# A change to a kernel

A Trainium2 kernel in Tile. Each change is traced through the code before it is run; then its result is given, and at the end why.

## The inputs

From the reference program:

~~~python
D_MODEL = 2048
BATCH = 1
SEQ = 256
DEPTH = 1
HEAD_DIM = 128
N_ATTN_HEADS = 8
ATTN_WIDTH = N_ATTN_HEADS * HEAD_DIM
CONV_CHANNELS = D_MODEL - ATTN_WIDTH
CONV_GROUPS = 8
MIX_WIDTH = ATTN_WIDTH + CONV_CHANNELS
IN_COLS = 3 * ATTN_WIDTH + 2 * CONV_CHANNELS
MOBA_BLOCK = 256
MOBA_TOPK = 3
Q_CHUNK = 64
CONV_WIDTH = 31
D_FF = 4 * D_MODEL
RMS_EPS = 1e-6
LN_EPS = 1e-5
kernel_name = 'hybrid_moba_conformer_layer'
_drawn_inputs = setup_inputs
def setup_inputs(seed: int = 0) -> dict:
    key = jax.random.key(seed)
    ks = jax.random.split(key, 14)
    f32 = jnp.float32
    def nrm(k, shape, scale):
        return jax.random.normal(k, shape, f32) * scale
    def gain(k, shape):
        return 1.0 + 0.02 * jax.random.normal(k, shape, f32)
    return {
        'x': nrm(ks[0], (BATCH, SEQ, D_MODEL), 1.0),
        'g_mix_pre': gain(ks[1], (DEPTH, D_MODEL)),
        'w_in': nrm(ks[2], (DEPTH, D_MODEL, IN_COLS), D_MODEL ** -0.5),
        'b_glu': nrm(ks[3], (DEPTH, 2 * CONV_CHANNELS), 0.02),
        'w_dw': nrm(ks[4], (DEPTH, CONV_WIDTH, CONV_CHANNELS), CONV_WIDTH ** -0.5),
        'b_dw': nrm(ks[5], (DEPTH, CONV_CHANNELS), 0.02),
        'ln_conv_g': gain(ks[6], (DEPTH, CONV_CHANNELS)),
        'ln_conv_b': nrm(ks[7], (DEPTH, CONV_CHANNELS), 0.02),
        'w_out': nrm(ks[8], (DEPTH, MIX_WIDTH, D_MODEL), MIX_WIDTH ** -0.5),
        'g_mix_post': gain(ks[9], (DEPTH, D_MODEL)),
        'g_ffn_pre': gain(ks[10], (DEPTH, D_MODEL)),
        'w_ff1': nrm(ks[11], (DEPTH, D_MODEL, D_FF), D_MODEL ** -0.5),
        'w_ff2': nrm(ks[12], (DEPTH, D_FF, D_MODEL), D_FF ** -0.5),
        'g_ffn_post': gain(ks[13], (DEPTH, D_MODEL)),
    }
def setup_inputs(seed=0):
    import zlib
    import numpy as np
    out = dict(_drawn_inputs(seed))
    spreads = {}
    factors = {'g_mix_pre': 3.007,
     'b_glu': 3.7,
     'ln_conv_g': 12.554,
     'ln_conv_b': 13.633,
     'g_mix_post': 3.733,
     'g_ffn_pre': 13.565,
     'g_ffn_post': 17.232,
     'b_dw': 5.899}
    for name, (base, spread) in spreads.items():
        noise = np.random.default_rng([zlib.crc32(name.encode()), seed]).standard_normal(out[name].shape)
        drawn = base * np.exp(spread * noise) if base else spread * noise
        out[name] = __import__('jax').numpy.asarray(drawn.astype(out[name].dtype))
    for name, factor in factors.items():
        out[name] = (out[name] * factor).astype(out[name].dtype)
    return out
~~~

## The kernel

This version passes the check below.

~~~python
from collections import deque
from contextlib import ExitStack
from functools import partial
import concourse.bass as bass
import concourse.tile as tile
from concourse import mybir
from concourse.masks import make_identity
from concourse._compat import with_exitstack
F32 = mybir.dt.float32
F32R = mybir.dt.float32r
BF16 = mybir.dt.bfloat16
AF = mybir.ActivationFunctionType
ALU = mybir.AluOpType
AX = mybir.AxisListType
P = 128
S = 256
NT = S // P
D = 2048
KD = D // P
AW = 1024
NH = 8
HD = 128
CC = 1024
GC = CC // P
CW = 31
PAD = CW - 1
FF = 8192
G = 512
CH = 1024
RMS_EPS = 1e-6
LN_EPS = 1e-5
MASKED = -1e36
@with_exitstack
def tile_hybrid_layer(
    ctx: ExitStack,
    tc: tile.TileContext,
    x: bass.AP,
    xt: bass.AP,
    vecs: bass.AP,
    weights: bass.AP,
    g_mix_post: bass.AP,
    g_ffn_post: bass.AP,
    out: bass.AP,
):
    nc = tc.nc
    x2, out2 = x[0], out[0]
    const = ctx.enter_context(tc.tile_pool(name="const", bufs=1))
    wpool = ctx.enter_context(tc.tile_pool(name="wpool", bufs=1))
    apool = ctx.enter_context(tc.tile_pool(name="apool", bufs=1))
    stat = ctx.enter_context(tc.tile_pool(name="stat", bufs=2))
    pmain = ctx.enter_context(tc.tile_pool(name="pmain", bufs=2, space=bass.MemoryType.PSUM))
    paux = ctx.enter_context(tc.tile_pool(name="paux", bufs=4, space=bass.MemoryType.PSUM))
    ones = const.tile([P, P], F32, name="ones")
    nc.vector.memset(ones, 1.0)
    eps4 = const.tile([P, 1], F32, name="eps4")
    nc.vector.memset(eps4, 4.0 * RMS_EPS)
    warm = const.tile([P, 1], F32, name="warm")
    nc.scalar.activation(warm, eps4, AF.Sigmoid)
    ph2 = None
    def aux(name):
        return paux.tile([P, G], F32, tag="aux", name=name)
    for _ in range(WARM):
        nc.tensor.matmul(aux("warm")[:, :P], ones, ones, start=True, stop=True)
    def acc():
        return pmain.tile([P, 2, G], F32, tag="mm", name="mm")
    due = {}
    fillers = {"vector": deque(), "gpsimd": deque()}
    clock = [0]
    def later(n, fn, *args):
        due.setdefault(clock[0] + n, deque()).append((fn, args))
    def tick():
        clock[0] += 1
        for fn, args in due.pop(clock[0], ()):
            fn(*args)
        for name, f in fillers.items():
            for _ in range(min(RATE[name], len(f))):
                f.popleft()()
    low_engine = [nc.vector]
    words = [0]
    def load_w(nk, width):
        n = nk * width
        chunk, at = divmod(words[0], CH)
        words[0] += n
        def view(t):
            return t[:, :n].rearrange("p (k c) -> p k c", k=nk)
        raw = wpool.tile([P, CH], F32, tag="raw", name="raw", bufs=RAW_BUFS)
        tc.keep_in_program_order(nc.sync.dma_start(raw[:, :n], weights[chunk, :, at:at + n]))
        hi = wpool.tile([P, CH], F32R, tag="whi", name="whi", bufs=SPLIT_BUFS)
        lo = wpool.tile([P, CH], F32R, tag="wlo", name="wlo", bufs=SPLIT_BUFS)
        nc.scalar.activation(hi[:, :n], raw[:, :n], AF.Copy)
        low_engine[0].tensor_sub(lo[:, :n], raw[:, :n], hi[:, :n].bitcast(F32))
        return view(hi), view(lo)
    def mm_rows(ps, a, ak, t, wh, wl, nk, first, last, pin=False):
        tok = slice(t * P, (t + 1) * P)
        for j in range(nk):
            h, l = a[:, ak + j, 0, tok], a[:, ak + j, 1, tok]
            m = nc.tensor.matmul(ps, h, wh[:, j, :], start=first and j == 0, stop=False)
            if pin and j == 0:
                tc.keep_in_program_order(m)
            nc.tensor.matmul(ps, h, wl[:, j, :], start=False, stop=False)
            nc.tensor.matmul(ps, l, wh[:, j, :], start=False, stop=last and j == nk - 1)
    def group_rows(a, ak0, nk, stagger=0, on_first=None, during=(), on_half=None):
        ps = acc()
        pt = [ps[:, t, :] for t in range(NT)]
        if on_half:
            pt[1] = [aux("half")[:, :S] for _ in range(2)]
        elif stagger:
            pt[1] = acc()[:, 1, :]
        def second(half, ak, wh, wl, first, last):
            cs = slice(half * S, (half + 1) * S)
            mm_rows(pt[1][half], a, ak, 1, wh[:, :, cs], wl[:, :, cs], 2, first, last)
        held = []
        for k in range(0, nk, 2):
            wh, wl = load_w(2, G)
            first, last = k == 0, k == nk - 2
            mm_rows(pt[0], a, ak0 + k, 0, wh, wl, 2, first, last)
            if k >= nk - 2 * stagger:
                held.append((ak0 + k, wh, wl, first, last))
            elif on_half:
                for half in range(2):
                    second(half, ak0 + k, wh, wl, first, last)
            else:
                mm_rows(pt[1], a, ak0 + k, 1, wh, wl, 2, first, last)
            if not (last and held):
                tick()
        if held:
            on_first(pt[0])
        if on_half:
            for half in range(2):
                for args in held:
                    second(half, *args)
                on_half(half, pt[1][half])
        elif held:
            for n, (ak, wh, wl, first, last) in enumerate(held):
                mm_rows(pt[1], a, ak, 1, wh, wl, 2, first, last, pin=True)
                if n < len(during):
                    during[n]()
                tick()
        return pt[1] if stagger else ps
    def mm_cols(ps, a, ak, wh, wl, nk, first, last, tok=slice(0, S), low=True, pin=False):
        for j in range(nk):
            for b in range(2):
                o = ps[:, b, :].rearrange("p (h s) -> p h s", h=2)
                cs = slice(b * P, (b + 1) * P)
                st, en = first and j == 0, last and j == nk - 1
                def with_low():
                    if low:
                        nc.tensor.matmul(o[:, 0, :], wl[:, j, cs], a[:, ak + j, 0, :],
                                         start=False, stop=False)
                if en:
                    with_low()
                m = nc.tensor.matmul(o[:, :, tok], wh[:, j, cs], a[:, ak + j, :, tok], start=st, stop=en)
                if pin and j == 0 and b == 0:
                    tc.keep_in_program_order(m)
                if not en:
                    with_low()
    def group_cols(a):
        ps = acc()
        for c in range(KD // 4):
            mm_cols(ps, a, 4 * c, *load_w(4, 2 * P), 4, c == 0, c == KD // 4 - 1)
            tick()
        return ps
    def first_cols(a, during, done):
        ps, held = (acc(), acc()), []
        per = KD // 4
        for n in range(2 * per):
            g, c = divmod(n, per)
            args = (ps[g], a, 4 * c, *load_w(4, 2 * P), 4, c == 0, c == per - 1)
            if n < len(during):
                mm_cols(*args[:-1], False, tok=slice(0, P), low=False)
                during[n]()
                held.append(args)
            if n < len(during) - 1:
                continue
            for args in (held if n < len(during) else (args,)):
                if n < len(during):
                    mm_cols(*args[:-2], False, args[-1], tok=slice(P, S), pin=True)
                else:
                    mm_cols(*args)
                if args[0] is ps[0] and args[-1]:
                    done(ps[0])
                tick()
        return ps[1]
    def merged(pool, ps):
        tb = pool.tile([P, 2, S], F32, tag="tb", name="tb", bufs=2)
        nc.scalar.activation(tb, ps[:, :, S:], AF.Copy)
        z = pool.tile([P, 2, S], F32, tag="z", name="z", bufs=4 if pool is ph2 else 2)
        nc.vector.tensor_add(z, ps[:, :, :S], tb)
        return z
    def over(a, n):
        return a[:, None, :].to_broadcast([P, n, S])
    def rsqrt_row(ss, prev4, name):
        v4 = stat.tile([P, 1], F32, name=f"v4_{name}")
        nc.vector.tensor_scalar(v4, ss, -4.0 / D, prev4, op0=ALU.mult, op1=ALU.subtract)
        y = stat.tile([P, 1], F32, name=f"y_{name}")
        nc.scalar.activation(y, ss, AF.Sqrt, scale=4.0 / D, bias=prev4)
        nc.vector.reciprocal(y, y)
        t = stat.tile([P, 1], F32, name=f"t_{name}")
        nc.vector.tensor_scalar(t, v4, y, y, op0=ALU.mult, op1=ALU.mult)
        r = stat.tile([P, 1], F32, name=f"r_{name}")
        nc.vector.tensor_scalar(r, t, 3.0, y, op0=ALU.add, op1=ALU.mult)
        return r
    def sums_before(cols, n, name):
        s = stat.tile([P, 1], F32, name=f"sb_{name}")
        nc.vector.reduce_sum(s, cols[:, :n], axis=AX.X)
        p4 = stat.tile([P, 1], F32, name=f"p4_{name}")
        nc.vector.tensor_scalar(p4, s, 4.0 / D, 4.0 * RMS_EPS, op0=ALU.mult, op1=ALU.add)
        return p4
    def square_sum(dst, src):
        junk = stat.tile([P, G], BF16, name="junk", bufs=1)
        nc.scalar.activation(junk[:, :src.shape[-1]], src, AF.Square, accum_out=dst)
    def token_rows(rs, dst):
        p = aux("prow")
        for t in range(NT):
            nc.tensor.transpose(p[:, t * P:(t + 1) * P], rs[t].to_broadcast([P, P]), ident)
        nc.vector.tensor_copy(dst, p[:, :S])
    cols = const.tile([P, NVEC], F32, name="cols")
    ident = const.tile([P, P], F32, name="ident")
    make_identity(nc, ident)
    def col(name, j):
        return cols[:, VEC_AT[name] + j:VEC_AT[name] + j + 1]
    def tap_col(g, k):
        return col("taps", g * CW + k)
    last_hi = [None]
    def high(dst, kb, src, gain, tok):
        last_hi[0] = nc.scalar.activation(dst[:, kb, 0, tok], src, AF.Copy, scale=gain)
    def low(dst, kb, src, gain, tok):
        nc.vector.scalar_tensor_tensor(dst[:, kb, 1, tok], src, gain,
                                       dst[:, kb, 0, tok].bitcast(F32),
                                       op0=ALU.mult, op1=ALU.subtract)
    def halves(dst, kb, src, gain, tok=slice(0, S)):
        high(dst, kb, src, gain, tok)
        low(dst, kb, src, gain, tok)
    xa = apool.tile([P, KD, 2, S], F32R, tag="a", name="xa")
    p1 = ExitStack()
    ph1 = p1.enter_context(tc.tile_pool(name="ph1", bufs=1))
    def x_piece(k0, nk):
        at, to = KD + k0 * S if k0 else 0, KD + (k0 + nk) * S
        tc.keep_in_program_order(nc.sync.dma_start(xraw[:, at:to], xt[:, at:to]))
        v = xraw[:, to - nk * S:to].rearrange("p (k s) -> p k s", k=nk)
        for j in range(nk):
            halves(xa, k0 + j, v[:, j, :], xraw[:, k0 + j:k0 + j + 1])
        sq = ph1.tile([P, 4, S], F32, tag=("v", "pT")[k0 // 4 % 2], name="xsq", bufs=2)
        nc.gpsimd.tensor_mul(sq[:, :nk, :], v, v)
        n = nk
        while n > 1:
            n //= 2
            nc.gpsimd.tensor_add(sq[:, :n, :], sq[:, :n, :], sq[:, n:2 * n, :])
        if k0:
            nc.gpsimd.tensor_add(totx, totx, sq[:, 0, :])
        else:
            nc.gpsimd.tensor_copy(totx, sq[:, 0, :])
    ma = ph1.tile([P, KD, 2, S], F32R, name="ma")
    Rx = const.tile([P, S], F32, name="Rx")
    Rq = const.tile([P, S], F32, name="Rq")
    r_x = []
    def lnt(name):
        return ph1.tile([P, S], F32, tag="lnt", name=name, bufs=4)
    totx = lnt("totx")
    def x_columns():
        p = aux("pss")
        for t in range(NT):
            nc.tensor.matmul(p[:, t:t + 1], totx[:, t * P:(t + 1) * P], ones[:, :1], start=True, stop=True)
        for t in range(NT):
            ss = stat.tile([P, 1], F32, name="ssx")
            nc.vector.tensor_copy(ss, p[:, t:t + 1])
            r_x.append(rsqrt_row(ss, eps4, f"x{t}"))
        later(1, x_rows)
    def x_rows():
        token_rows(r_x, Rx)
        nc.vector.tensor_scalar_mul(Rq, Rx, HD ** -0.5)
    dist = const.tile([P, 3 * P], F32, name="dist")
    def distances():
        for n, at in ((1, 0), (2, P)):
            tc.keep_in_program_order(
                nc.gpsimd.iota(dist[:, at:at + n * P], pattern=[[1, n * P]], base=-at,
                               channel_multiplier=-1, allow_small_or_imprecise_dtypes=True))
        dmask = ph1.tile([P, 3 * P], F32, tag="sc", name="dmask", bufs=2)
        nc.gpsimd.tensor_scalar(dmask, dist, 0.0, MASKED, op0=ALU.is_gt, op1=ALU.mult)
        nc.gpsimd.tensor_add(dist, dist, dmask)
    def first_groups():
        ps = (acc(), acc())
        k = 0
        for nk in FIRST:
            x_piece(k, nk)
            args = (k, nk, k == 0, k + nk == KD)
            for g in range(2):
                wh, wl = load_w(nk, 2 * P)
                mm_cols(ps[g], xa, k, wh, wl, nk, k == 0, k + nk == KD)
                tick()
                if g == 0 and k + nk == KD:
                    zg = merged(ph1, ps[0])
            k += nk
        return zg, merged(ph1, ps[1])
    def tap_work(g):
        def src(k):
            return hpad[:, g, k:k + S]
        def tap(k):
            nc.vector.scalar_tensor_tensor(y[:, g, :], src(k), tap_col(g, k), y[:, g, :],
                                           op0=ALU.mult, op1=ALU.add)
        def tap_2(k):
            t = ph1.tile([P, S], F32, name="tp", bufs=3)
            nc.scalar.activation(t, src(k), AF.Copy, scale=tap_col(g, k))
            nc.gpsimd.tensor_add(y[:, g, :], y[:, g, :], t)
        def first():
            nc.scalar.activation(y[:, g, :], src(0), AF.Identity, scale=tap_col(g, 0),
                                 bias=col("bdw", g))
        name, fn = ("gpsimd", tap_2) if g in POOL_TAPS else ("vector", tap)
        first()
        fillers[name].extend(partial(fn, k) for k in range(1, CW))
    def gate_out(z, g, sig):
        nc.gpsimd.tensor_mul(z, z, over(Rx, 2))
        for b in range(2):
            nc.scalar.activation(sig[:, b, :], z[:, b, :], AF.Sigmoid, bias=col("bglu", GC + g + b))
    def value_out(z, g, sig):
        nc.gpsimd.tensor_mul(z, z, over(Rx, 2))
        for b in range(2):
            nc.vector.scalar_tensor_tensor(hpad[:, g + b, PAD:], z[:, b, :], col("bglu", g + b),
                                           sig[:, b, :], op0=ALU.add, op1=ALU.mult)
            tap_work(g + b)
    def glu(zg, zv, g):
        sig = ph1.tile([P, 2, S], F32, tag="sig", name="sig")
        gate_out(zg, g, sig)
        value_out(zv, g, sig)
    xraw = apool.tile([P, GC * (2 * S + PAD)], F32, tag="yx", name="xraw")
    zg, zv = first_groups()
    tc.keep_in_program_order(nc.sync.dma_start(cols, vecs))
    later(2, x_columns)
    distances()
    yx = apool.tile([P, GC * (2 * S + PAD)], F32, tag="yx", name="yx")
    hpad = yx[:, :GC * (S + PAD)].rearrange("p (g s) -> p g s", g=GC)
    y = yx[:, GC * (S + PAD):].rearrange("p (g s) -> p g s", g=GC)
    nc.gpsimd.memset(hpad[:, :, :PAD], 0.0)
    later(4, glu, zg, zv, 0)
    for i in range(1, 4):
        sig = ph1.tile([P, 2, S], F32, tag="sig", name="sig")
        gate_out(merged(ph1, group_cols(xa)), 2 * i, sig)
        value_out(merged(ph1, group_cols(xa)), 2 * i, sig)
    def head_cols(ps, R, tag):
        z = merged(ph1, ps)
        tt = ph1.tile([P, 2, S], F32, tag=tag, name=tag)
        nc.gpsimd.tensor_mul(tt, z, over(R, 2))
        return tt
    def scores(pair, qT, kT, pT):
        sc = ph1.tile([P, 2, 3 * P], F32, tag="sc", name="sc", bufs=2)
        mx = stat.tile([P, 2, 2], F32, name="mx")
        sm = stat.tile([P, 2, 2], F32, name="sm")
        for h in range(2):
            p = aux("psc")
            nc.tensor.matmul(p[:, :P], qT[:, h, :P], kT[:, h, :P], start=True, stop=True)
            nc.tensor.matmul(p[:, P:3 * P], qT[:, h, P:], kT[:, h, :], start=True, stop=True)
            slope = 2.0 ** (-8.0 * (2 * pair + h + 1) / NH)
            nc.vector.scalar_tensor_tensor(sc[:, h, :], dist, slope, p[:, :3 * P],
                                           op0=ALU.mult, op1=ALU.add)
        nc.vector.reduce_max(mx[:, :, 0], sc[:, :, :P], axis=AX.X)
        nc.vector.reduce_max(mx[:, :, 1], sc[:, :, P:], axis=AX.X)
        nc.vector.tensor_scalar_mul(mx, mx, -1.0)
        parts = [(h, t, sc[:, h, :P] if t == 0 else sc[:, h, P:]) for h in range(2) for t in range(NT)]
        for h, t, s in parts:
            nc.scalar.activation(s, s, AF.Exp, bias=mx[:, h, t:t + 1], accum_out=sm[:, h, t:t + 1])
        nc.vector.reciprocal(sm, sm)
        for h, t, s in parts:
            nc.vector.tensor_scalar_mul(s, s, sm[:, h, t:t + 1])
        later(3, weights_t, sc, pT)
    def weights_t(sc, pT):
        for h in range(2):
            p = aux("ppt")
            for j in range(3):
                nc.tensor.transpose(p[:, j * P:(j + 1) * P], sc[:, h, j * P:(j + 1) * P], ident)
            nc.scalar.activation(pT[:, h, :], p[:, :3 * P], AF.Copy)
    def split(dst, kb, n, src):
        hi = dst[:, kb:kb + n, 0, :]
        nc.scalar.activation(hi, src, AF.Copy)
        nc.vector.tensor_sub(dst[:, kb:kb + n, 1, :], src, hi.bitcast(F32))
    def values(half, pTs, v):
        for b in range(2):
            p = aux("pav").rearrange("p (j s) -> p j s", j=2)
            for j in range(2):
                h = 2 * b + j
                hs = slice(h * HD, (h + 1) * HD)
                nc.tensor.matmul(p[:, j, :], v[:, 0, hs], pTs[b][:, j, :2 * P], start=True, stop=False)
                nc.tensor.matmul(p[:, j, P:], v[:, 1, hs], pTs[b][:, j, 2 * P:], start=False, stop=True)
            split(ma, 4 * half + 2 * b, 2, p)
    def channel_mean(src, name):
        tot = lnt(f"tot_{name}")
        nc.vector.reduce_sum(tot, src.rearrange("p g s -> p s g"), axis=AX.X)
        p = aux(f"pm_{name}")
        nc.tensor.matmul(p[:, :S], ones, tot, start=True, stop=True)
        return p[:, :S]
    ysq = hpad[:, :, :S]
    def ln_1():
        mu = lnt("mu")
        nc.vector.tensor_scalar_mul(mu, channel_mean(y, "mu"), 1.0 / CC)
        nc.vector.tensor_sub(y, y, over(mu, GC))
        nc.scalar.activation(ysq, y, AF.Square)
    def ln_2():
        var = channel_mean(ysq, "var")
        v1 = lnt("v1")
        nc.vector.tensor_scalar(v1, var, 1.0 / CC, LN_EPS, op0=ALU.mult, op1=ALU.add)
        rs = lnt("rs")
        nc.scalar.activation(rs, v1, AF.Sqrt)
        nc.vector.reciprocal(rs, rs)
        tn = lnt("tn")
        nc.vector.tensor_mul(tn, rs, rs)
        nc.vector.tensor_mul(tn, tn, v1)
        nc.vector.tensor_scalar(tn, tn, -0.5, 1.5, op0=ALU.mult, op1=ALU.add)
        nc.vector.tensor_mul(rs, rs, tn)
        nc.vector.tensor_mul(y, y, over(rs, GC))
        for g in range(GC):
            last = nc.scalar.activation(ysq[:, g, :], y[:, g, :], AF.Silu,
                                        bias=col("lnb", g), scale=col("lng", g))
        with tc.issue_after(last.ins):
            nc.scalar.activation(warm, eps4, AF.Sqrt)
        for b in range(4):
            split(ma, GC + 2 * b, 2, ysq[:, 2 * b:2 * b + 2, :])
    def ln_when_ready():
        if any(fillers.values()):
            later(1, ln_when_ready)
        else:
            ln_1()
            later(4, ln_2)
    for half in range(2):
        pTs = []
        for b in range(2):
            qT = head_cols(group_cols(xa), Rq, "qT")
            kT = head_cols(group_cols(xa), Rx, "kT")
            pT = ph1.tile([P, 2, 3 * P], F32, tag="pT", name="pT", bufs=2)
            pTs.append(pT)
            later(3, scores, 2 * half + b, qT, kT, pT)
        if half:
            later(1, ln_when_ready)
        ps = group_rows(xa, 0, KD)
        v = ph1.tile([P, NT, G], F32, tag="v", name="v", bufs=2)
        for t in range(NT):
            nc.scalar.activation(v[:, t, :], ps[:, t, :], AF.Copy, scale=r_x[t])
        later(1, values, half, pTs, v)
    gains = [ph1.tile([P, G], F32, tag=tag, name="gains") for tag in ("qT", "kT", "sig")]
    gains.append(ph1.tile([P, G], F32, tag="z", name="gains", bufs=2))
    for n in range(4):
        nc.gpsimd.dma_start(gains[n], g_mix_post[:, n * G:(n + 1) * G].to_broadcast([P, G]))
    part = []
    for c in range(3):
        ps = group_rows(ma, 0, NH)
        pc = ph1.tile([P, NT, G], F32, tag="v" if c < 2 else "pT", name="part", bufs=2)
        nc.scalar.activation(pc, ps, AF.Copy)
        part.append(pc)
    mg = ph1.tile([P, NT, G], F32, tag="pT", name="mg", bufs=2)
    xs = apool.tile([P, NT, D], F32, tag="yx", name="xs")
    nc.gpsimd.dma_start(xs, x2.rearrange("(t p) d -> p t d", p=P))
    ssq = [stat.tile([P, 4], F32, name=f"ssq{t}") for t in range(NT)]
    for c in range(3):
        ps = group_rows(ma, NH, GC)
        pc = part[c]
        nc.vector.tensor_add(pc, ps, pc)
        for t in range(NT):
            square_sum(ssq[t][:, c:c + 1], pc[:, t, :])
            nc.gpsimd.tensor_mul(pc[:, t, :], pc[:, t, :], gains[c])
    part.append(mg)
    p4m = [None] * NT
    ha = apool.tile([P, KD, 2, S], F32R, tag="a", name="ha")
    r_f = [None] * NT
    def mix_scale(t, ps):
        square_sum(ssq[t][:, 3:4], ps)
        r = rsqrt_row(ssq[t][:, 3:4], p4m[t], f"m{t}")
        for c in range(3):
            hidden(t, r, c)
        tc.keep_in_program_order(nc.vector.tensor_mul(mg[:, t, :], ps, gains[3]))
        hidden(t, r, 3)
    def hidden(t, r, c):
        hs = xs[:, t, c * G:(c + 1) * G]
        nc.vector.scalar_tensor_tensor(hs, part[c][:, t, :], r, hs, op0=ALU.mult, op1=ALU.add)
    def hidden_t(t, c):
        tok = slice(t * P, (t + 1) * P)
        pt = aux("pt")
        blocks = [(kb, pt[:, j * P:(j + 1) * P], col("gffn", kb))
                  for j, kb in enumerate(range(4 * c, 4 * c + 4))]
        for kb, src, gain in blocks:
            nc.tensor.transpose(src, xs[:, t, kb * P:(kb + 1) * P], ident)
        for kb, src, gain in blocks:
            high(ha, kb, src, gain, tok)
        for kb, src, gain in blocks:
            low(ha, kb, src, gain, tok)
    def hidden_scale(t):
        ss = stat.tile([P, 4], F32, name="ssh")
        with tc.issue_after(last_hi[0].ins):
            for c in range(4):
                square_sum(ss[:, c:c + 1], xs[:, t, c * G:(c + 1) * G])
        tot = stat.tile([P, 1], F32, name="toth")
        nc.vector.reduce_sum(tot, ss, axis=AX.X)
        r_f[t] = rsqrt_row(tot, eps4, f"h{t}")
    def before_last():
        for t in range(NT):
            p4m[t] = sums_before(ssq[t], 3, f"m{t}")
    later(2, before_last)
    def turned(t, *cs):
        return lambda: [hidden_t(t, c) for c in cs]
    ps1 = group_rows(ma, 0, KD, stagger=HOLD, on_first=lambda ps: mix_scale(0, ps),
                     during=[turned(0, *cs) for cs in TURN_FIRST])
    with tc.high_priority():
        mix_scale(1, ps1)
    Rf = const.tile([P, S], F32, name="Rf")
    NQ = 4
    QF = FF // NQ
    KQ = QF // P
    ssf = [stat.tile([P, 5], F32, name=f"ssf{t}") for t in range(NT)]
    p4f = [None] * NT
    def relu_squared(z, ua, kb):
        t = ph2.tile([P, 2, S], F32, name="rl", bufs=2)
        nc.vector.scalar_tensor_tensor(t, z, 0.0, over(Rf, 2), op0=ALU.max, op1=ALU.mult)
        nc.scalar.activation(ua[:, kb:kb + 2, 0, :], t, AF.Square)
        nc.gpsimd.tensor_mul(t, t, t)
        nc.vector.tensor_sub(ua[:, kb:kb + 2, 1, :], t, ua[:, kb:kb + 2, 0, :].bitcast(F32))
    low_engine[0] = nc.gpsimd
    clock_1 = clock[0]
    later(5, hidden_scale, 0)
    later(6, hidden_scale, 1)
    later(8, token_rows, r_f, Rf)
    ps_first = []
    def first_done(ps):
        nonlocal ph2, gbc_ffn, fp
        p1.close()
        ph2 = ctx.enter_context(tc.tile_pool(name="ph2", bufs=1))
        gbc_ffn = ph2.tile([P, D], F32, name="gbc_ffn")
        nc.gpsimd.dma_start(gbc_ffn, g_ffn_post.to_broadcast([P, D]))
        fp = ph2.tile([P, NT, D], F32, name="fp")
        ps_first.append(merged(ph2, ps))
    gbc_ffn = fp = None
    ps_b = first_cols(ha, [turned(1, *cs) for cs in TURN_SECOND], first_done)
    ps_first.append(merged(ph2, ps_b))
    low_engine[0] = nc.vector
    def out_part(t, ps, at, n, i):
        fc = fp[:, t, at:at + n]
        nc.vector.tensor_add(fc, ps, fc)
        square_sum(ssf[t][:, i:i + 1], fc)
        nc.gpsimd.tensor_mul(fc, fc, gbc_ffn[:, at:at + n])
    def out_scale(t, i):
        r = rsqrt_row(ssf[t][:, i:i + 1], p4f[t], f"f{t}")
        for a, b in OUT:
            cs = slice(a, b)
            nc.vector.scalar_tensor_tensor(fp[:, t, cs], fp[:, t, cs], r, xs[:, t, cs],
                                           op0=ALU.mult, op1=ALU.add)
            nc.sync.dma_start(out2[t * P:(t + 1) * P, cs], fp[:, t, cs])
    def before_out(t, n):
        p4f[t] = sums_before(ssf[t], n, f"f{t}")
    def out_first(ps):
        out_part(0, ps, 3 * G, G, 3)
        out_scale(0, 3)
    def out_half(half, ps):
        out_part(1, ps, 3 * G + half * S, S, 3 + half)
        if half:
            out_scale(1, 4)
        else:
            before_out(1, 4)
    for q in range(NQ):
        ua = ph2.tile([P, KQ, 2, S], F32R, tag="ua", name="ua")
        for c in range(QF // (2 * P)):
            if q or c > 2:
                relu_squared(merged(ph2, group_cols(ha)), ua, 2 * c)
                continue
            z = ps_first[c] if c < 2 else merged(ph2, group_cols(ha))
            later(max(1, clock_1 + AFTER_SCALE[c] - clock[0]), relu_squared, z, ua, 2 * c)
        for c in range(4):
            end = q == NQ - 1
            fc = fp[:, :, c * G:(c + 1) * G]
            if end and c == 3:
                later(1, before_out, 0, 3)
                group_rows(ua, 0, KQ, stagger=HOLD, on_first=out_first, on_half=out_half)
                continue
            ps = group_rows(ua, 0, KQ)
            if q == 0:
                nc.scalar.activation(fc, ps, AF.Copy)
                continue
            nc.vector.tensor_add(fc, ps, fc)
            if end:
                for t in range(NT):
                    square_sum(ssf[t][:, c:c + 1], fc[:, t, :])
                    nc.gpsimd.tensor_mul(fc[:, t, :], fc[:, t, :], gbc_ffn[:, c * G:(c + 1) * G])
WARM = 6
RAW_BUFS = 4
SPLIT_BUFS = 7
FIRST = (1, 1, 2, 2, 2, 2, 2, 2, 2)
RATE = {"vector": 3, "gpsimd": 2}
POOL_TAPS = (1, 3, 5)
HOLD = 6
TURN_FIRST = ((), (0,), (1,), (2,), (3,))
TURN_SECOND = ((), (), (), (0,), (1,), (2, 3))
AFTER_SCALE = (9, 10, 13)
OUT = ((0, 256), (256, 512), (512, 1024), (1024, 1536), (1536, 1792), (1792, 2048))
_VECS = (("gffn", KD), ("bglu", 2 * GC), ("bdw", GC), ("lng", GC), ("lnb", GC),
         ("taps", GC * CW))
VEC_AT = {n: sum(c for _, c in _VECS[:i]) for i, (n, _) in enumerate(_VECS)}
NVEC = sum(c for _, c in _VECS)
def _layout(i):
    import numpy as np
    def block(w, k0, nk, c0, width):
        n = CH // width
        b = w[k0 * P:(k0 + nk) * P, c0:c0 + width].reshape(nk // n, n, P, width)
        return b.transpose(0, 2, 1, 3).reshape(nk // n, P, CH)
    w_in, w_out, w_ff1, w_ff2 = (np.asarray(i[n])[0] for n in ("w_in", "w_out", "w_ff1", "w_ff2"))
    W = 2 * P
    b = []
    cs = [slice(3 * AW + s * CC, 3 * AW + s * CC + W) for s in (1, 0)]
    at, first = 0, []
    for nk in FIRST:
        for c in cs:
            rows = w_in[at * P:(at + nk) * P, c].reshape(nk, P, W)
            first.append(rows.transpose(1, 0, 2).reshape(P, nk * W))
        at += nk
    b.append(np.concatenate(first, axis=1).reshape(P, -1, CH).transpose(1, 0, 2))
    for g in range(1, 4):
        b += [block(w_in, 0, KD, 3 * AW + CC + g * W, W), block(w_in, 0, KD, 3 * AW + g * W, W)]
    for h in range(2):
        for p in range(2):
            b += [block(w_in, 0, KD, s * AW + h * G + p * W, W) for s in range(2)]
        b.append(block(w_in, 0, KD, 2 * AW + h * G, G))
    b += [block(w_out, k0, NH, c * G, G) for k0 in (0, NH) for c in range(3)]
    b.append(block(w_out, 0, KD, 3 * G, G))
    for q in range(4):
        b += [block(w_ff1, 0, KD, q * D + c * W, W) for c in range(D // W)]
        b += [block(w_ff2, q * KD, KD, c * G, G) for c in range(4)]
    def columns(v):
        return np.asarray(v).reshape(-1, P).T
    taps = np.asarray(i["w_dw"])[0].reshape(CW, GC, P).transpose(2, 1, 0).reshape(P, GC * CW)
    vecs = [columns(i[n]) for n in ("g_ffn_pre", "b_glu", "b_dw", "ln_conv_g", "ln_conv_b")]
    x = np.asarray(i["x"])
    return {
        "x": x,
        "xt": np.concatenate([columns(i["g_mix_pre"]),
                              x[0].T.reshape(KD, P, S).transpose(1, 0, 2).reshape(P, KD * S)], axis=1),
        "vecs": np.concatenate(vecs + [taps], axis=1),
        "weights": np.concatenate(b),
        "g_mix_post": np.asarray(i["g_mix_post"]),
        "g_ffn_post": np.asarray(i["g_ffn_post"]),
    }
def kernel(**inputs):
    import numpy as _np
    import concourse.bacc as _bacc
    import concourse.tile as _tile
    from concourse import mybir as _mybir
    from concourse.bass_utils import run_bass_kernel_spmd as _run
    nc = _bacc.Bacc("TRN2", target_bir_lowering=False, num_devices=1)
    arrays, args = {}, []
    for name, a in _layout(inputs).items():
        a = _np.ascontiguousarray(a)
        arrays[f"in_{name}_dram"] = a
        args.append(nc.dram_tensor(f"in_{name}_dram", a.shape, _mybir.dt.from_np(a.dtype),
                                   kind="ExternalInput").ap())
    args.append(nc.dram_tensor("out_0_dram", (1, S, D), F32, kind="ExternalOutput").ap())
    with _tile.TileContext(nc, schedule_with_timeline_sim=True) as tc:
        tile_hybrid_layer(tc, *args)
    r = _run(nc, [arrays], core_ids=[0])
    return r.results[0]["out_0_dram"]
~~~

## The check

Each version is built for the chip and then run in the instruction-level simulator with its race detector on. The run must end, and the outputs must be finite and agree with the reference within bounds. A version can fail by a data race, a semaphore race, a deadlock, NaN or inf, wrong values, a read of memory that it has not written, or a refusal by the build. The simulator fills memory that was never written with NaN and refuses most reads of bytes that still belong to an earlier tile. Tile gives a tile its slot at its first write; tiles of one tag take their slots in the order in which the code first writes them, while other ready work may be reordered; a deadlock over slots is found when the kernel is built.

## Change 1, to the kernel above

~~~diff
--- before.py
+++ after.py
@@ -64,7 +64,8 @@
     def acc():
         return pmain.tile([P, 2, G], F32, tag="mm", name="mm")
     due = {}
-    fillers = {"vector": deque(), "gpsimd": deque()}
+    fillers = deque()
+    rate = [RATE[0]]
     clock = [0]
     def later(n, fn, *args):
         due.setdefault(clock[0] + n, deque()).append((fn, args))
@@ -72,23 +73,26 @@
         clock[0] += 1
         for fn, args in due.pop(clock[0], ()):
             fn(*args)
-        for name, f in fillers.items():
-            for _ in range(min(RATE[name], len(f))):
-                f.popleft()()
+        for _ in range(min(rate[0], len(fillers))):
+            fillers.popleft()()
     low_engine = [nc.vector]
     words = [0]
-    def load_w(nk, width):
+    def load_raw(nk, width):
         n = nk * width
         chunk, at = divmod(words[0], CH)
         words[0] += n
+        raw = wpool.tile([P, CH], F32, tag="raw", name="raw", bufs=RAW_BUFS)
+        tc.keep_in_program_order(nc.sync.dma_start(raw[:, :n], weights[chunk, :, at:at + n]))
+        return raw[:, :n]
+    def load_w(nk, width):
+        n = nk * width
         def view(t):
             return t[:, :n].rearrange("p (k c) -> p k c", k=nk)
-        raw = wpool.tile([P, CH], F32, tag="raw", name="raw", bufs=RAW_BUFS)
-        tc.keep_in_program_order(nc.sync.dma_start(raw[:, :n], weights[chunk, :, at:at + n]))
+        raw = load_raw(nk, width)
         hi = wpool.tile([P, CH], F32R, tag="whi", name="whi", bufs=SPLIT_BUFS)
         lo = wpool.tile([P, CH], F32R, tag="wlo", name="wlo", bufs=SPLIT_BUFS)
-        nc.scalar.activation(hi[:, :n], raw[:, :n], AF.Copy)
-        low_engine[0].tensor_sub(lo[:, :n], raw[:, :n], hi[:, :n].bitcast(F32))
+        nc.scalar.activation(hi[:, :n], raw, AF.Copy)
+        low_engine[0].tensor_sub(lo[:, :n], raw, hi[:, :n].bitcast(F32))
         return view(hi), view(lo)
     def mm_rows(ps, a, ak, t, wh, wl, nk, first, last, pin=False):
         tok = slice(t * P, (t + 1) * P)
@@ -160,6 +164,18 @@
             mm_cols(ps, a, 4 * c, *load_w(4, 2 * P), 4, c == 0, c == KD // 4 - 1)
             tick()
         return ps
+    def mm_words(ps, a, ak, nk, first, last):
+        w = load_raw(nk, 2 * P).rearrange("p (k c) -> p k c", k=nk)
+        for j in range(nk):
+            for b in range(2):
+                nc.tensor.matmul(ps[:, b, :S], w[:, j, b * P:(b + 1) * P], a[:, ak + j, :],
+                                 start=first and j == 0, stop=last and j == nk - 1)
+    def group_words(a):
+        ps = acc()
+        for c in range(KD // 4):
+            mm_words(ps, a, 4 * c, 4, c == 0, c == KD // 4 - 1)
+            tick()
+        return ps[:, :, :S]
     def first_cols(a, during, done):
         ps, held = (acc(), acc()), []
         per = KD // 4
@@ -228,18 +244,16 @@
         nc.vector.scalar_tensor_tensor(dst[:, kb, 1, tok], src, gain,
                                        dst[:, kb, 0, tok].bitcast(F32),
                                        op0=ALU.mult, op1=ALU.subtract)
-    def halves(dst, kb, src, gain, tok=slice(0, S)):
-        high(dst, kb, src, gain, tok)
-        low(dst, kb, src, gain, tok)
     xa = apool.tile([P, KD, 2, S], F32R, tag="a", name="xa")
     p1 = ExitStack()
     ph1 = p1.enter_context(tc.tile_pool(name="ph1", bufs=1))
+    xg = ph1.tile([P, KD, S], F32, tag="ma", name="xg")
     def x_piece(k0, nk):
         at, to = KD + k0 * S if k0 else 0, KD + (k0 + nk) * S
         tc.keep_in_program_order(nc.sync.dma_start(xraw[:, at:to], xt[:, at:to]))
         v = xraw[:, to - nk * S:to].rearrange("p (k s) -> p k s", k=nk)
         for j in range(nk):
-            halves(xa, k0 + j, v[:, j, :], xraw[:, k0 + j:k0 + j + 1])
+            nc.vector.tensor_scalar_mul(xg[:, k0 + j, :], v[:, j, :], xraw[:, k0 + j:k0 + j + 1])
         sq = ph1.tile([P, 4, S], F32, tag=("v", "pT")[k0 // 4 % 2], name="xsq", bufs=2)
         nc.gpsimd.tensor_mul(sq[:, :nk, :], v, v)
         n = nk
@@ -250,7 +264,6 @@
             nc.gpsimd.tensor_add(totx, totx, sq[:, 0, :])
         else:
             nc.gpsimd.tensor_copy(totx, sq[:, 0, :])
-    ma = ph1.tile([P, KD, 2, S], F32R, name="ma")
     Rx = const.tile([P, S], F32, name="Rx")
     Rq = const.tile([P, S], F32, name="Rq")
     r_x = []
@@ -280,45 +293,44 @@
         nc.gpsimd.tensor_add(dist, dist, dmask)
     def first_groups():
         ps = (acc(), acc())
+        z = [ph1.tile([P, 2, S], F32, tag="z", name="z", bufs=2) for _ in range(2)]
         k = 0
         for nk in FIRST:
             x_piece(k, nk)
-            args = (k, nk, k == 0, k + nk == KD)
             for g in range(2):
-                wh, wl = load_w(nk, 2 * P)
-                mm_cols(ps[g], xa, k, wh, wl, nk, k == 0, k + nk == KD)
+                mm_words(ps[g], xg, k, nk, k == 0, k + nk == KD)
                 tick()
-                if g == 0 and k + nk == KD:
-                    zg = merged(ph1, ps[0])
+                if k + nk == KD:
+                    nc.scalar.activation(z[g], ps[g][:, :, :S], AF.Copy)
             k += nk
-        return zg, merged(ph1, ps[1])
+        return z
+    def split_x(k):
+        nc.scalar.activation(xa[:, k:k + 2, 0, :], xg[:, k:k + 2, :], AF.Copy)
+        nc.vector.tensor_sub(xa[:, k:k + 2, 1, :], xg[:, k:k + 2, :], xa[:, k:k + 2, 0, :].bitcast(F32))
     def tap_work(g):
         def src(k):
             return hpad[:, g, k:k + S]
         def tap(k):
             nc.vector.scalar_tensor_tensor(y[:, g, :], src(k), tap_col(g, k), y[:, g, :],
                                            op0=ALU.mult, op1=ALU.add)
-        def tap_2(k):
-            t = ph1.tile([P, S], F32, name="tp", bufs=3)
-            nc.scalar.activation(t, src(k), AF.Copy, scale=tap_col(g, k))
-            nc.gpsimd.tensor_add(y[:, g, :], y[:, g, :], t)
-        def first():
-            nc.scalar.activation(y[:, g, :], src(0), AF.Identity, scale=tap_col(g, 0),
-                                 bias=col("bdw", g))
-        name, fn = ("gpsimd", tap_2) if g in POOL_TAPS else ("vector", tap)
-        first()
-        fillers[name].extend(partial(fn, k) for k in range(1, CW))
+        nc.scalar.activation(y[:, g, :], src(0), AF.Identity, scale=tap_col(g, 0),
+                             bias=col("bdw", g))
+        fillers.extend(partial(tap, k) for k in range(1, CW))
+    def scaled(src):
+        z = ph1.tile([P, 2, S], F32, tag="z", name="z", bufs=2)
+        nc.vector.tensor_mul(z, src, over(Rx, 2))
+        return z
     def gate_out(z, g, sig):
-        nc.gpsimd.tensor_mul(z, z, over(Rx, 2))
         for b in range(2):
             nc.scalar.activation(sig[:, b, :], z[:, b, :], AF.Sigmoid, bias=col("bglu", GC + g + b))
     def value_out(z, g, sig):
-        nc.gpsimd.tensor_mul(z, z, over(Rx, 2))
         for b in range(2):
             nc.vector.scalar_tensor_tensor(hpad[:, g + b, PAD:], z[:, b, :], col("bglu", g + b),
                                            sig[:, b, :], op0=ALU.add, op1=ALU.mult)
             tap_work(g + b)
     def glu(zg, zv, g):
+        for z in (zg, zv):
+            nc.gpsimd.tensor_mul(z, z, over(Rx, 2))
         sig = ph1.tile([P, 2, S], F32, tag="sig", name="sig")
         gate_out(zg, g, sig)
         value_out(zv, g, sig)
@@ -332,10 +344,13 @@
     y = yx[:, GC * (S + PAD):].rearrange("p (g s) -> p g s", g=GC)
     nc.gpsimd.memset(hpad[:, :, :PAD], 0.0)
     later(4, glu, zg, zv, 0)
+    for k in range(0, KD, 2):
+        later(6 + k, split_x, k)
     for i in range(1, 4):
         sig = ph1.tile([P, 2, S], F32, tag="sig", name="sig")
-        gate_out(merged(ph1, group_cols(xa)), 2 * i, sig)
-        value_out(merged(ph1, group_cols(xa)), 2 * i, sig)
+        gate_out(scaled(group_words(xg)), 2 * i, sig)
+        value_out(scaled(group_words(xg)), 2 * i, sig)
+    rate[0] = RATE[1]
     def head_cols(ps, R, tag):
         z = merged(ph1, ps)
         tt = ph1.tile([P, 2, S], F32, tag=tag, name=tag)
@@ -414,11 +429,12 @@
         for b in range(4):
             split(ma, GC + 2 * b, 2, ysq[:, 2 * b:2 * b + 2, :])
     def ln_when_ready():
-        if any(fillers.values()):
+        if fillers:
             later(1, ln_when_ready)
         else:
             ln_1()
             later(4, ln_2)
+    ma = ph1.tile([P, KD, 2, S], F32R, tag="ma", name="ma")
     for half in range(2):
         pTs = []
         for b in range(2):
@@ -579,8 +595,7 @@
 RAW_BUFS = 4
 SPLIT_BUFS = 7
 FIRST = (1, 1, 2, 2, 2, 2, 2, 2, 2)
-RATE = {"vector": 3, "gpsimd": 2}
-POOL_TAPS = (1, 3, 5)
+RATE = (6, 2)
 HOLD = 6
 TURN_FIRST = ((), (0,), (1,), (2,), (3,))
 TURN_SECOND = ((), (), (), (0,), (1,), (2, 3))
~~~

### Trace

1. Hunks, in order.
   - `fillers` becomes one deque, with `rate = [RATE[0]]`. `tick()` pops `rate[0]` entries.
   - `load_w` is split into `load_raw` (tag `raw`, `words`) and the hi/lo part (`whi`, `wlo`).
   - `mm_words`/`group_words` are new: plain F32 matmuls into `ps[:, b, :S]`, tag `mm`.
   - `halves` is removed. `xg` [128,16,256] F32 goes under tag `ma`, and `x_piece` writes `xg` instead of `xa`.
   - `ma` moves down and gets tag `ma`.
   - `first_groups` uses `mm_words` and copies into two `z` tiles. `split_x` fills `xa` from `xg`.
   - `tap_work` puts every channel on the vector engine. `scaled` is new, and `gate_out`/`value_out` lose the multiply by `Rx`, which moves to `glu`.
   - Eight `later(6 + k, split_x, k)` are added, then `rate[0] = RATE[1]` after the GLU loop.
   - `ln_when_ready` tests the single deque. `RATE = (6, 2)`, and `POOL_TAPS` is gone.

2. `load_raw`: are the words still read in layout order? `words[0] += n` happens once per call, and `load_w` now only recomputes `n`. `FIRST` gives 256-word pieces at 0, 256, 512, 768, then 512-word pieces, and none crosses a 1024-word chunk. `group_words` makes four calls of 4*256 = 1024, which matches `block(w_in, 0, KD, ..., W)`. Closed.

3. `mm_words`: are the operands and banks legal? Weights are [128,128] F32 and moving is `a[:, ak + j, :]`, [128,256] F32, both in SBUF. Output `ps[:, b, :S]` is 1 KiB in bank b of the two-bank tile. `start=first and j == 0` occurs once per bank, so no second group clears the bits there; the Trainium skill's PSUM page says the clear covers the whole 2 KiB bank. Readers take only `[:, :, :S]`, so the unwritten upper halves are never read. Closed.

4. `xg`: who writes and who reads? `x_piece` writes block `k0+j` from `xraw`, with the gain at `xraw[:, k0+j]`, which the first DMA loads (columns 0 to 16+256). `mm_words` then reads blocks k to k+nk-1, all written by then. Closed.

5. `z`: two slots. `z[0]` and `z[1]` are written at the end of `first_groups` and last read in `glu`, at loop tick 4. The third `z`, in `scaled`, is first written after the four ticks of the first `group_words`. Each later `z` follows the last use of the one two before it. `Rx` is needed by `glu` at tick 4 and by `scaled` after it; `x_columns` runs at tick 2 and `x_rows` at tick 3. `scaled` has one PSUM input, which is legal. `sig` is first written by `glu` at tick 4, then by the loop, in that order. Closed.

6. `split_x`: is `xa` complete before `group_cols(xa)`? Calls land at loop ticks 6, 8, ..., 20. The GLU loop has 6 groups of 4 ticks = 24. All eight are emitted before tick 24, so `xa` is complete. `xg`'s last read is also before `values`, the first writer of `ma`, so the shared slot passes on cleanly. The slot is 32 KiB per partition; `xg` covers the lower 16 KiB, and blocks 8 to 15 of `ma` lie in the upper 16 KiB.

7. The tap queue: 8 channels of 30 taps = 240 entries, now in one deque. Does it empty in time? Count by loop ticks:
   - tick 4: `glu` runs first and adds 60, then 6 pop: 54 left.
   - ticks 5 to 8: 24 pop, 30 left. `value_out` for i=1 adds 60: 90.
   - ticks 9 to 16: 48 pop, 42 left. i=2 adds 60: 102.
   - ticks 17 to 24: 48 pop, 54 left. i=3 adds 60: 114.
   
   Then `rate[0] = RATE[1]`, which is 2.

8. Attention ticks A, counted from 1. Each half has four `group_cols` of 4 ticks (16) and one `group_rows(xa, 0, KD)` of 8 ticks, so 24. After half 0: 114 - 48 = 66. After half 1 (A=48): 18. `later(1, ln_when_ready)` is registered at A=40 and reposts itself from A=41 on, since the deque is not empty.

9. Next comes `for c in range(3): ps = group_rows(ma, 0, NH)`: 8 blocks in steps of 2, 4 ticks per group, A=49 to A=60. The 18 entries need 9 ticks, so the last two pop at A=57, after that tick's due work. At A=58 `if fillers:` is false: `ln_1()` is emitted and `later(4, ln_2)` lands at A=62.

10. Who reads `ma` blocks 8 to 15, and when? The only writer is in `ln_2`: `split(ma, GC + 2 * b, 2, ...)`, with GC=8. After A=60 the second loop starts `group_rows(ma, NH, GC)`:
    - k=0: `mm_rows(pt[0], a, 8, 0, ...)` and `t=1` read `ma[:, 8..9, :, :]`, then tick A=61 (nothing due).
    - k=2: both read `ma[:, 10..11, :, :]`, then tick A=62, which first calls `ln_2`.
    
    So matmuls on blocks 8 to 11 are traced before any instruction that writes them. Dependencies follow the traced order: the later write waits for the read, not the reverse.

11. Check against the old rates: was this slack there before? The vector deque took 3 per tick for 5 channels. After tick 4, 27; after tick 8, 15+30=45; after 16, 21+30=51; after 24, 27+60=87, gone at A=29. The gpsimd deque took 2 per tick for three channels: 58 after tick 4 if both were counted, but only channel 1's 30 are its own, so 28; after tick 8, 20+30=50; after 16, 34+30=64; after 24, 48, gone at A=48.

12. Step 11's gpsimd figures correct themselves to 28 after tick 4. With 48 left at A=0 and 2 per tick, that deque empties at A=24. Both are empty before A=41, so `ln_1` ran at A=41 and `ln_2` at A=45, well before A=60. The change moved `ln_2` 17 ticks later, past its reader.

13. What do the early matmuls find? Blocks 8 to 11 are bytes 16 to 24 KiB of the slot. `xg` never covered them, and no other write reaches `ma` there. They hold the simulator's fill.

14. Could a slot deadlock come first? `xs` (tag `yx`, one slot) is first written by a gpsimd DMA traced between A=60 and A=61, while `ln_2` still uses `yx`. That DMA must wait for `yx`'s last reader. `ln_2` uses vector, scalar and tensor work only; its writes wait on the early matmuls, which need weights and PSUM but not `xs`. No cycle shows.

15. Weighing: operands, slots, word order and the `xa` split all close. The fault is the tap count: 114 entries left at 2 per tick put `ln_2` at A=62, while `group_rows(ma, NH, GC)` reads blocks 8 to 11 from A=60. It follows from trace order, so it holds on every schedule. The forecast is a read of never-written memory.

Verdict before the run: it reads memory that it has not written, or goes out of bounds (chance of passing: 4 in 100).

### Result

The version read memory that it had not written, or went out of bounds.

~~~text
RuntimeError: Attempt to read data for sbuf tensor ma_740 (id: 93) accessed memory that's uninitialized
~~~

## Trying a fix

Step 10 found it: `ma_740` (id: 93) is likely the tile `ma`, whose blocks 8 to 11 are read before `ln_2` writes them. The 114 taps must be gone by A=41; `RATE` needs 3 after the GLU loop, which keeps the single queue.

~~~diff
--- before.py
+++ after.py
@@ -596,5 +596,5 @@
 SPLIT_BUFS = 7
 FIRST = (1, 1, 2, 2, 2, 2, 2, 2, 2)
-RATE = (6, 2)
+RATE = (6, 3)
 HOLD = 6
 TURN_FIRST = ((), (0,), (1,), (2,), (3,))
~~~

At 3 per tick the 114 entries last 38 ticks, so at A=41 the deque is empty, `ln_1` is emitted there and `ln_2` at A=45, as in the kernel before the change. All of `ma` is then written before A=60. No tile or space is added. The remaining risk is wrong values or a race that the early stop hid; the plain F32 products and the order of `z` and `xa` look sound. Chance of passing: 88 in 100.

The patched version passed the check.

The run confirms that raising the second rate cures this order, and no other fault showed; the patched version was not run on a chip. It gives up the slower second rate, and the order still rests on tick counts. "must be gone by A=41" is too strict: emptying by tick 55 puts `ln_2` at 60, in time. Nor was 3 the one way: `RATE = (7, 2)` leaves 93, gone at tick 47, untested.

## Why change 1 failed

The rule comes from the code: nothing ties the matmuls of `group_rows(ma, NH, GC)` to `ln_2` except tick counts, and dependencies follow emission order. Before the change `any(fillers.values())` guarded `ln_1` in the same way; the two deques, each popped at its own rate, emptied early enough.

A chip would be harmed (not run): by the emitted order those matmuls take whatever the bytes hold, and `ln_2` writes too late.

The trace in hindsight. The forecast was right, and by the real cause. Steps 7 to 10 decided it, and their counts hold when recounted.

Step 11 is false where it says of the gpsimd deque "gone at A=48": 48 is the number of entries left, and at 2 per tick they are gone at tick 24, as step 12 corrects.

The first result settles step 15: the unwritten read in `ma` came first. It bears out step 14 as well: a deadlock over slots is found when the kernel is built, and this version was built and ran as far as that read. The patched version passed, so no second fault lay behind it in this check.

To carry over. When a change merges work queues or alters how many entries a tick pops, recount the tick at which the queue empties and compare any producer that waits for an empty queue with the first reader of its output in emission order.
